# A change to a kernel

A Trainium2 kernel in raw Bass. Each change is traced through the code before it is run; then its result is given, and at the end why.

## The inputs

From the reference program:

~~~python
D_MODEL = 1024
BATCH = 1
SEQ = 1024
DEPTH = 2
GRID_W = 64
Q_BLOCK = 128
HEAD_DIM = 64
EPS = 1e-6
ROPE_THETA = 10000.0
A_HEADS = 8
A_KV_HEADS = 2
A_GROUPS = A_HEADS // A_KV_HEADS
A_Q = A_HEADS * HEAD_DIM
A_KV = A_KV_HEADS * HEAD_DIM
A_OUT = A_Q
B_HEADS = 8
B_NOPE = 64
B_ROPE = 32
B_V = 64
B_Q_LORA = 256
B_KV_LORA = 128
B_OUT = B_HEADS * B_V
C_HEADS = 16
C_KV_HEADS = 4
C_GROUPS = C_HEADS // C_KV_HEADS
C_Q = C_HEADS * HEAD_DIM
C_KV = C_KV_HEADS * HEAD_DIM
WINDOW = 128
EVEN_IN = A_Q + 2 * A_KV + A_OUT + B_Q_LORA + B_KV_LORA + B_ROPE + B_OUT
EVEN_MIX = A_OUT + B_OUT
ODD_IN = C_Q + 2 * C_KV + C_Q
ODD_MIX = C_Q
N_EVEN = (DEPTH + 1) // 2
N_ODD = DEPTH // 2
DEPTH_2 = 1
CHUNK = 64
D_MIX = D_MODEL
D_LRU = D_MIX // 2
LRU_BLOCKS = 8
LRU_BLOCK = D_LRU // LRU_BLOCKS
CONV_WIDTH = 4
LRU_C = 8.0
GLA_HEADS = 4
GLA_DV = (D_MIX - D_LRU) // GLA_HEADS
GLA_DK = GLA_DV // 2
GLA_K = GLA_HEADS * GLA_DK
GLA_V = GLA_HEADS * GLA_DV
GATE_RANK = 16
GATE_TAU = 16.0
def setup_inputs(seed=0):
    out = dict(first_inputs(seed))
    for name, value in second_inputs(seed + 1).items():
        if name != "x":
            out[name + "_2"] = value
    return out
def setup_inputs(seed=0):
    import zlib
    import numpy as np
    out = dict(_drawn_inputs(seed))
    spreads = {}
    factors = {'norm_w': 8.0,
     'a_q_norm': 8.0,
     'a_k_norm': 8.0,
     'b_q_lora_norm': 8.0,
     'b_kv_lora_norm': 8.0,
     'c_sink': 8.0,
     'norm1_2': 2.899,
     'lru_ba_2': 36.326,
     'lru_bi_2': 32.542,
     'gla_b_alpha_2': 8.0,
     'gla_norm_2': 6.818,
     'norm2_2': 4.29,
     'final_norm_2': 7.767,
     'conv_b_2': 3.217}
    for name, (base, spread) in spreads.items():
        noise = np.random.default_rng([zlib.crc32(name.encode()), seed]).standard_normal(out[name].shape)
        drawn = base * np.exp(spread * noise) if base else spread * noise
        out[name] = __import__('jax').numpy.asarray(drawn.astype(out[name].dtype))
    for name, factor in factors.items():
        out[name] = (out[name] * factor).astype(out[name].dtype)
    return out
~~~

## The kernel

This version passes the check below. Parts that the changes do not touch are left out, as marked.

~~~python
from contextlib import ExitStack
import numpy as np
import concourse.bass as bass
from concourse import mybir
F32 = mybir.dt.float32
F32R = mybir.dt.float32r
ALU = mybir.AluOpType
ACT = mybir.ActivationFunctionType
AX_X = mybir.AxisListType.X
P = 128
SEQ = 1024
DM = 1024
TT = SEQ // P
DT = DM // P
HALF = 512
HD = 64
EPS = 1e-6
GRID_W = 64
THETA = 10000.0
A_HEADS, A_KV = 8, 2
B_HEADS, B_NOPE, B_ROPE = 8, 64, 32
B_QL, B_KVL = 256, 128
C_HEADS, C_KV = 16, 4
GLA_HEADS, GLA_K, GLA_V, CHUNK = 4, 256, 512, 64
D_LRU, LRU_BLOCKS = 512, 8
D_FF = 2816
LRU_C = 8.0
GATE_TAU = 16.0
# ... lines 29 to 33 left out
def shape_constants():
# ... lines 35 to 37 left out
    ones = np.ones((P, P), f)
# ... lines 39 to 52 left out
    row, col = tok // GRID_W, tok % GRID_W
# ... lines 54 to 62 left out
    inside = np.tile((tok % CHUNK != 0).astype(f)[None, :], (P, 1))
# ... lines 64 to 71 left out
class Count:
    def __init__(self, nc, ctx, name, owner):
        self.sem = ctx.enter_context(nc.semaphore(name))
# ... lines 75 to 77 left out
    def up(self, instruction):
        instruction.then_inc(self.sem, 1)
    def item(self, t):
        return self.n + t + 1
class Steps:
    def __init__(self, count, i=0, per=0):
        self.c, self.i, self.per, self.k = count, i, per, 0
    def step(self, instruction):
        self.c.up(instruction)
        self.k += 1
        return self.now()
    def before(self):
        return (self.c.sem, self.c.n + self.i * self.per, 0)
    def now(self):
        return (self.c.sem, self.c.n + self.i * self.per + self.k, self.k)
class Body:
# ... lines 94 to 100 left out
    def close(self, rounds=1):
        for s in self.all:
            s.c.n += s.k * rounds
def wait(engine, *tokens):
    last = {}
    for sem, value, rank in tokens:
        if id(sem) not in last or rank > last[id(sem)][2]:
            last[id(sem)] = (sem, value, rank)
    for sem, value, _ in last.values():
        engine.wait_ge(sem, value)
def span(base, i, stride, width=1):
    if isinstance(i, int):
        return slice(base + i * stride, base + i * stride + width)
    return bass.ds(i * stride + base, width)
def build(nc, d, where, per_round):
    pe, act, dve, pool, sp = nc.tensor, nc.scalar, nc.vector, nc.gpsimd, nc.sync
    ctx = ExitStack()
    taken = {}
    with ctx:
# ... lines 120 to 125 left out
        mod_tiles, mod_sum, mod_moved = count("mod_tiles", dve), count("mod_sum", pe), count("mod_moved", act)
# ... lines 127 to 132 left out
        def sb(stack, name, shape, dt=F32, side="left"):
            names[name] = names.get(name, 0) + 1
            return stack.enter_context(nc.sbuf_tensor(f"{name}_{names[name]}", shape, dt, side=side))
        def load(name, dst, src):
            if name not in loads:
                loads[name] = [ctx.enter_context(nc.semaphore(name)), 0]
            sp.dma_start(dst, src).then_inc(loads[name][0], 16)
            loads[name][1] += 16
            return (loads[name][0], loads[name][1], loads[name][1])
        def join(engines=(pe, act, dve, pool, sp)):
            for e in engines:
                for c in counts:
                    e.wait_ge(c.sem, c.n)
        def straight():
            return Body(main)
# ... lines 148 to 164 left out
        ps = ctx.enter_context(nc.psum_tensor("ps", [P, 8, HALF], F32))
        def pair(b, r=slice(0, P)):
            return ps[r, b:b + 2, :].rearrange("p b n -> p (b n)")
# ... lines 168 to 190 left out
        R = Residual()
        MOD = sb(ctx, "MOD", [P, 48])
# ... lines 193 to 195 left out
        IDENT = sb(ctx, "IDENT", [P, P])
        EPSC = sb(ctx, "EPSC", [P, 1])
        ONEC, ZERO = sb(ctx, "ONEC", [P, TT]), sb(ctx, "ZERO", [P, P])
        MS, SR, RC = (sb(ctx, n, [P, TT]) for n in ("MS", "SR", "RC"))
        def const(name):
            a, n = where[name]
            return d["consts"][:, a:a + n]
        got_ident = load("l_ident", IDENT[:, :], const("ident"))
        class Modulation:
# ... lines 205 to 207 left out
            def slice(self, S, layer, i, u):
                t = 2 * i + u
                sp.wait_ge(mod_tiles.sem, mod_tiles.item(t - 2))
                sp.dma_start(self.w[:, u, :, :], d["ada_w"][layer].rearrange("(k p) n -> p k n", p=P)[
                    :, :, span(u * 512, i, 1024, 512)]).then_inc(self.loaded[u], 16)
                dve.wait_ge(self.loaded[u], 16 * i + 16 + 48 * layer)
                dve.wait_ge(mod_sum.sem, mod_sum.item(t - 2))
                before = []
                for k in range(DT):
                    acc, w, c = self.acc[:, u, k % 2, :], self.w[:, u, k, :], CS[:, k:k + 1]
                    if k >= 2:
                        wait(dve, before[k - 2])
                        ins = dve.scalar_tensor_tensor(acc, w, c, acc, ALU.mult, ALU.add)
                    else:
                        ins = dve.tensor_scalar(acc, w, c, None, ALU.mult)
# ... lines 223 to 239 stand in the diff
                S = straight()
                dve.wait_ge(mod_moved.sem, mod_moved.n)
                m, g = MOD[:, 24 * layer:24 * layer + 24], col["ada_b"][:, 24 * layer:24 * layer + 24]
                wait(dve, S.dve.step(dve.tensor_tensor(m, m, g, ALU.add)))
                t = S.dve.step(dve.scalar_tensor_tensor(GS[:, layer, :], MOD[:, 24 * layer + 8:24 * layer + 16], 1.0,
                                                        col["norm_w"][:, 8 * layer:8 * layer + 8], ALU.add, ALU.mult))
                wait(dve, t)
                wait(act, t)
                S.close()
        def start_squares():
            S = straight()
            wait(pe, S.dve.step(dve.memset(R.sq[:, 1, :], 0.0)))
            S.pe.step(pe.matmul(ps[:, 4, 0:TT], ZERO[:, :], ONEC[:, :], start=True, stop=True, skip_group_check=True))
            S.close()
        def square(t, slot, x):
            act.wait_ge(sq_summed.sem, sq_summed.item(t - 1))
            sq_made.up(act.activation(R.sq[:, slot, :], x, ACT.Square))
        def add_squares(t, slot):
            pe.wait_ge(sq_made.sem, sq_made.item(t))
# ... lines 259 to 262 left out
        def squares_beside(S, t, part):
            act.wait_ge(ev_dve.sem, ev_dve.item(t))
            square(t, part[1], R.x[:, tile_of(part), :])
            add_squares(t - 1, 1 - part[1])
        def inverse_rms():
# ... lines 268 to 272 left out
            wait(act, S.dve.step(dve.tensor_scalar(MS[:, :], ps[:, 4, 0:TT], 1.0 / DM, EPS, ALU.mult, ALU.add)))
            wait(dve, S.act.step(act.activation(SR[:, :], MS[:, :], ACT.Sqrt)))
            wait(dve, S.dve.step(dve.reciprocal(RC[:, :], SR[:, :])))
            spread = R.sq[:, 0, :].rearrange("p (t n) -> p t n", t=TT)
            wait(pe, S.dve.step(dve.tensor_copy(spread, RC[:, :].unsqueeze(2).to_broadcast([P, TT, P]))))
# ... lines 278 to 283 left out
        CS = sb(ctx, "CS", [P, DT])
        st = ExitStack()
        with st:
# ... lines 287 to 293 left out
            wait(sp, S.dve.step(dve.memset(PACKB[:, :], 0.0)))
# ... lines 295 to 301 left out
            col = {}
# ... lines 303 to 321 left out
            wait(dve, S.act.step(act.activation(CS[:, :], col["c"], ACT.Silu)))
# ... lines 323 to 326 left out
            left = []
            for f in range(DT):
                b = 2 * (f % 2)
                if f >= 2:
                    wait(pe, left[f - 2])
                for t in range(TT):
                    ins = pe.transpose(pair(b)[:, t * P:(t + 1) * P], XIN[:, t, f * P:(f + 1) * P], IDENT[:, :])
                wait(dve, S.pe.step(ins))
                left.append(S.dve.step(dve.tensor_copy(R.x[:, f, :], pair(b))))
                wait(act, left[-1])
                square(f, f % 2, R.x[:, f, :])
                add_squares(f - 1, 1 - f % 2)
            S.close()
# ... lines 340 to 346 stand in the diff
        def normalize(HH, HL, gain, shift):
            st = ExitStack()
            with st:
                S = straight()
                T1 = sb(st, "T1", [P, 2, SEQ])
                scaled, high, low = {}, {}, {}
                for f in range(DT + 1):
                    if f < DT:
# ... lines 355 to 359 left out
                        high[f] = S.act.step(act.activation(HH[:, f, :], T1[:, f % 2, :], ACT.Identity,
                                                            bias=shift[:, f:f + 1] if shift is not None else 0.0))
# ... lines 362 to 369 left out
        def split(HH, HL, SRC, n):
            S = straight()
            for f in range(n):
                wait(dve, S.act.step(act.activation(HH[:, f, :], SRC[:, f, :], ACT.Copy)))
# ... lines 374 to 380 left out
        def prepare(W, slot, t, i, part, source, kt, m):
            sp.wait_ge(w_low.sem, w_low.item(t - 2))
            pieces = source(W.raw[:, slot, 0:kt, 0:m], part)
            for part_dst, part_src in pieces:
                sp.dma_start(part_dst, part_src).then_inc(w_loaded[slot], 16)
            act.wait_ge(w_loaded[slot], w_loads[slot] + 16 * len(pieces) * (i + 1))
            act.wait_ge(w_used.sem, w_used.item(t - 2))
            w_high.up(act.activation(W.high[:, slot, 0:kt, 0:m], W.raw[:, slot, 0:kt, 0:m], ACT.Copy))
            pool.wait_ge(w_high.sem, w_high.item(t))
# ... lines 390 to 392 left out
        def products(W, slot, t, kt, high, low, m):
            pe.wait_ge(w_high.sem, w_high.item(t))
            pe.wait_ge(w_low.sem, w_low.item(t))
# ... lines 396 to 401 left out
        def project(W, n, source, kt, high, low, epilogue, gone, m=P, then=None, beside=None):
            wait(pe, *[(c.sem, c.n, 0) for c in counts if c.owner is not pe])
# ... lines 404 to 459 left out
        class Rope:
# ... lines 461 to 465 left out
            def epilogue(self, dst, gain=lambda part: 1.0, rows=P):
                r, G, T2 = slice(0, rows), self.G, self.T2
                def run(S, t, part, b):
# ... lines 469 to 476 left out
                    pe.wait_ge(ev_act.sem, ev_act.item(t))
                    wait(pe, *g, *self.done(S))
# ... lines 479 to 487 left out
                    if self.norm:
                        wait(act, m)
                        wait(dve, S.act.step(act.activation(self.RS[r, :], pair(4, r), ACT.Sqrt, scale=1.0 / self.norm,
                                                            bias=EPSC[r, 0:1])))
                        wait(dve, S.dve.step(dve.reciprocal(self.RS[r, :], self.RS[r, :])), a, c)
                        wait(dve, S.dve.step(dve.tensor_tensor(T2[r, :], T2[r, :], G[r, :], ALU.add)))
# ... lines 494 to 500 left out
            def done(self, S):
                return [self.last[1]] if self.last[0] is S else S.before()
        att = ExitStack()
        with att:
            MIX = sb(att, "MIX", [P, DT, SEQ])
# ... lines 506 to 510 left out
            with pr:
# ... lines 512 to 517 left out
                normalize(HH, HL, GS[:, 0, :], MOD[:, 0:8])
                R.leave()
                QKG = sb(pr, "QKG", [P, 5])
                S = straight()
                S.dve.step(dve.tensor_scalar(QKG[:, 0:4], col["a_q_norm"].to_broadcast([P, 4]), HD ** -0.5, None, ALU.mult))
                wait(act, S.dve.step(dve.tensor_copy(QKG[:, 4:5], col["a_k_norm"])))
                S.close()
                from_qk, from_v, from_kr, from_cq = (columns(w_in, E_Q), columns(w_in, E_V), columns(w_in, E_KR, B_ROPE),
                                                     columns(w_in, E_CQ))
                with ExitStack() as mod_st:
# ... lines 528 to 534 stand in the diff
                with tab:
                    cosA, sinA, swapA, blk = (sb(tab, n, [P, where[n][1]]) for n in ("cosA", "sinA", "swapA", "blk64"))
                    for t_, n in ((cosA, "cosA"), (sinA, "sinA"), (swapA, "swapA"), (blk, "blk64")):
                        got = load("l_tabA", t_[:, :], const(n))
                    wait(dve, got)
                    wait(pe, got)
                    rope = Rope(tab, "A", swapA, cosA, sinA, blk, HD)
                    project(W, 5, from_qk, DT, HH, HL,
                            rope.epilogue(lambda part: QKA[:, tile_of(part), :], lambda part: QKG[:, span(part[1], part[0], 2)]),
                            ev_act, then=(from_v, P))
# ... lines 545 to 558 left out
                with tab:
                    cosB, sinB, swapB = (sb(tab, n, [P, where[n][1]]) for n in ("cosB", "sinB", "swapB"))
                    for t_, n in ((cosB, "cosB"), (sinB, "sinB"), (swapB, "swapB")):
                        got = load("l_tabB", t_[:, :], const(n))
                    wait(dve, got)
                    wait(pe, got)
# ... lines 565 to 572 left out
                    wait(dve, S.act.step(act.activation(KRS[32:64, :], KR[0:32, :], ACT.Copy)))
# ... lines 574 to 580 left out
                with tab:
                    LAT, SQ2, RS2 = sb(tab, "LAT", [P, 3, SEQ]), sb(tab, "SQ2", [P, SEQ]), sb(tab, "RS2", [P, SEQ])
                    ones = sb(tab, "ones_l", [P, P])
                    project(W, 3, from_cq, DT, HH, HL, to_sbuf(lambda part: LAT[:, tile_of(part), :]), ev_act)
                    S = straight()
                    wait(pe, S.dve.step(dve.memset(ones[:, :], 1.0)))
                    wait(act, (ev_act.sem, ev_act.n, 0))
                    summed, low = [], []
                    for tiles, gain, HI, LO in (((0, 1), col["q_lora"], CQH, CQL), ((2,), col["kv_lora"], CKH, CKL)):
# ... lines 590 to 597 left out
                        root = S.act.step(act.activation(RS2[:, :], pair(4), ACT.Sqrt, scale=1.0 / (P * len(tiles)),
                                                         bias=EPSC[:, 0:1]))
# ... lines 600 to 683 left out
            def dense_heads(A, S, queries, keys, values, shared_values, mix_tile):
# ... lines 685 to 687 left out
                heads = Heads(S, start, queries, values, s_tok, pv_tok)
# ... lines 689 to 768 left out
            with bt:
# ... lines 770 to 774 left out
                with pr:
# ... lines 776 to 789 left out
                    project(W, 4, nope, 2, CQH, CQL, to_sbuf(lambda part: QN[:, tile_of(part), :], scale=scale), ev_act,
                            then=(ropes, P))
# ... lines 792 to 795 left out
                    UV, UVH, UVL = (sb(pr, n, [P, B_HEADS * HD], dt) for n, dt in (("UV", F32), ("UVH", F32R), ("UVL", F32R)))
                    got = load("l_uv", UV[:, :], d["b_w_uv"][0].rearrange("c h e -> c (h e)"))
# ... lines 798 to 855 left out
        with att:
            MIX = sb(att, "MIX1", [P, DT, SEQ])
            pr = ExitStack()
            with pr:
# ... lines 860 to 872 left out
                project(W, DT, from_gates, DT, HH, HL, to_sbuf(lambda part: MIX[:, tile_of(part), :], ACT.Silu), ev_act,
                        then=(from_q, P))
                project(W, DT, from_q, DT, HH, HL, to_sbuf(lambda part: QC[:, tile_of(part), :], scale=HD ** -0.5), ev_act,
                        then=(from_kv, P))
# ... lines 877 to 887 left out
            with ct:
# ... lines 889 to 891 left out
                AWAY, SLOPE, SINK = sb(ct, "AWAY", [P, WIN]), sb(ct, "SLOPE", [P, C_HEADS]), sb(ct, "SINK", [P, C_HEADS])
# ... lines 893 to 895 left out
                got = load("l_tabC", SINK[:, :], d["c_sink"][0:1, :].to_broadcast([P, C_HEADS]))
# ... lines 897 to 905 left out
                with rounds(C_KV) as (i, S):
# ... lines 907 to 929 left out
                    heads = Heads(S, start, operands, values, s_tok, pv_tok)
                    for s in range(steps + 4):
# ... lines 932 to 979 left out
                        if 3 <= s < steps + 3:
# ... lines 981 to 983 left out
                            wait(pe, h_tok[p], l_tok[p], *heads.vready[p // 8], *([o2_tok[g - 2]] if g >= 2 else []))
# ... lines 985 to 1012 left out
        with ExitStack() as st:
            SCALE = sb(st, "SCALE", [P, SEQ])
            S = straight()
            wait(dve, S.dve.step(dve.tensor_copy(SCALE[:, :], pair(6))))
            wait(pe, S.dve.now())
            S.close()
            start_squares()
            S = straight()
            for f in range(DT):
                y = S.dve.step(dve.scalar_tensor_tensor(R.x[:, f, :], R.x[:, f, :], col["final_norm"][:, f:f + 1], SCALE[:, :],
                                                        ALU.mult, ALU.mult))
                wait(act, y)
                square(f, f % 2, R.x[:, f, :])
                add_squares(f - 1, 1 - f % 2)
            S.close()
            inverse_rms()
            join()
# ... lines 1030 to 1035 stand in the diff
                HH, HL = sb(pr, "HH2", [P, DT, SEQ], F32R), sb(pr, "HL2", [P, DT, SEQ], F32R)
                W = Weights(pr, "s")
                w_in = d["w_in_2"][0]
                from_gates = columns_in_turn(w_in, S_LG, S_G)
# ... lines 1040 to 1045 stand in the diff
                q_scale = (GLA_K // GLA_HEADS) ** -0.5
                def qk_tile(part):
                    return (QG, KG)[part[0]][:, part[1], :]
                from_xv, from_qk = columns_in_turn(w_in, S_LX, S_V), columns(w_in, S_Q)
                from_z = columns(w_in, S_Z + 16 - P)
                gelu, silu = (to_sbuf(lambda part: MIX[:, part[0] + 4 * part[1], :], f) for f in (ACT.Gelu_apprx_tanh, ACT.Silu))
                project(W, 8, from_gates, DT, HH, HL, in_turn(gelu, silu), ev_act, then=(from_xv, P))
                project(W, 8, from_xv, DT, HH, HL, in_turn(to_sbuf(lambda part: LX[:, part[0], 3:SEQ + 3]),
                                                           to_sbuf(lambda part: VG[:, part[0], :])), ev_act, then=(from_qk, P))
# ... lines 1055 to 1229 stand in the diff
            pr = ExitStack()
            with pr:
                MH, ML = sb(pr, "MH2", [P, DT, SEQ], F32R), sb(pr, "ML2", [P, DT, SEQ], F32R)
                W = Weights(pr, "so")
                from_out = columns(d["w_out_2"][0], 0)
                prepare_first(W, from_out, DT)
                split(MH, ML, MIX, DT)
                R.enter_squares()
                start_squares()
                project(W, DT, from_out, DT, MH, ML, add_residual(), ev_dve, beside=squares_beside)
# ... lines 1240 to 1242 left out
        with ff:
# ... lines 1244 to 1255 left out
            def prepare_tile(i, j, nth):
                slot, t, (v, g) = (first + j) % 2, i * tiles_a_round + j, divmod(j % tiles_a_round, 2)
                c0 = g * D_FF + v * P + (2 * P if j == tiles_a_round else 0)
                sp.wait_ge(w_low.sem, w_low.item(t - 2))
                sp.dma_start(W.raw[:, slot, :, :], w1[:, :, span(c0, i, 2 * P, P)]).then_inc(w_loaded[slot], 16)
                act.wait_ge(w_loaded[slot], nth)
                act.wait_ge(w_used.sem, w_used.item(t - 2))
                w_high.up(act.activation(W.high[:, slot, :, :], W.raw[:, slot, :, :], ACT.Copy))
                pool.wait_ge(w_high.sem, w_high.item(t))
# ... lines 1265 to 1268 left out
            with rounds(D_FF // (2 * P)) as (i, S):
                before = S.before()
                wait(sp, before[3])
                sp.dma_start(OW[:, :, :], w2[i]).then_inc(ow_loaded, 16)
                ready = []
                for j in range(tiles_a_round):
# ... lines 1275 to 1278 left out
                    pe.wait_ge(gone.sem, gone.item(2 * i + v - 1))
                    products(W, slot, t, DT, HH, HL, P)
                    if g == 0:
                        act.wait_ge(w_used.sem, w_used.item(t))
# ... lines 1283 to 1303 left out
                def out_products(n, k):
                    cs = slice(n * P, (n + 1) * P)
# ... lines 1306 to 1325 left out
        with ExitStack() as st:
# ... lines 1327 to 1341 left out
            left = []
# ... lines 1343 to 1380 left out
~~~

## The check

Each version is built for the chip and then run in the instruction-level simulator with its race detector on. The run must end, and the outputs must be finite and agree with the reference within bounds. A version can fail by a data race, a semaphore race, a deadlock, NaN or inf, wrong values, a read of memory that it has not written, or a refusal by the build. The simulator fills memory that was never written with NaN and refuses most reads of bytes that still belong to an earlier tile.

## Change 1, to the kernel above

~~~diff
--- before.py
+++ after.py
@@ -223,17 +223,15 @@
                     if k < DT - 1:
                         before.append(S.dve.step(ins))
                 mod_tiles.up(ins)
-                def rest():
-                    pe.wait_ge(mod_tiles.sem, mod_tiles.item(t))
-                    pe.wait_ge(mod_moved.sem, mod_moved.item(t - 2))
-                    for m in range(4):
-                        for h in range(2):
-                            ins = pe.matmul(ps[:, 6 + u, m:m + 1], self.acc[:, u, h, m * P:(m + 1) * P], ONEC[:, 0:1],
-                                            start=(h == 0), stop=(h == 1))
-                    mod_sum.up(ins)
-                    act.wait_ge(mod_sum.sem, mod_sum.item(t))
-                    mod_moved.up(act.activation(MOD[:, span(24 * layer + 4 * u, i, 8, 4)], ps[:, 6 + u, 0:4], ACT.Copy))
-                return rest
+                pe.wait_ge(mod_tiles.sem, mod_tiles.item(t))
+                pe.wait_ge(mod_moved.sem, mod_moved.item(t - 2))
+                for m in range(4):
+                    for h in range(2):
+                        ins = pe.matmul(ps[:, 6 + u, m:m + 1], self.acc[:, u, h, m * P:(m + 1) * P], ONEC[:, 0:1],
+                                        start=(h == 0), stop=(h == 1))
+                mod_sum.up(ins)
+                act.wait_ge(mod_sum.sem, mod_sum.item(t))
+                mod_moved.up(act.activation(MOD[:, span(24 * layer + 4 * u, i, 8, 4)], ps[:, 6 + u, 0:4], ACT.Copy))
             def close(self, layer):
                 for c in (mod_tiles, mod_sum, mod_moved):
                     c.n += 6
@@ -340,7 +338,7 @@
             M = Modulation(st)
             with rounds(3) as (i, S):
                 for u in range(2):
-                    M.slice(S, 0, i, u)()
+                    M.slice(S, 0, i, u)
             M.close(0)
             inverse_rms()
             join()
@@ -528,7 +526,7 @@
                     M = Modulation(mod_st)
                     project(W, 8, from_gates, DT, HH, HL, to_sbuf(lambda part: MIX[:, part[0] + 4 * part[1], :], ACT.Silu),
                             ev_act, then=(from_qk, P),
-                            beside=lambda S, t, part: None if isinstance(t, int) else M.slice(S, 1, *part)())
+                            beside=lambda S, t, part: None if isinstance(t, int) else M.slice(S, 1, *part))
                     M.close(1)
                     join()
                 tab = ExitStack()
@@ -1030,6 +1028,7 @@
         mx = ExitStack()
         with mx:
             MIX = sb(mx, "MIX2", [P, DT, SEQ])
+            SP, NSP = sb(mx, "SP", [P, 8, 4]), sb(mx, "NSP", [P, 3, 4])
             out_st = ExitStack()
             pr = ExitStack()
             with pr:
@@ -1040,6 +1039,27 @@
                 prepare_first(W, from_gates, DT)
                 normalize(HH, HL, col["norm1"], None)
                 R.sq_stack.close()
+                S = straight()
+                def then(ins):
+                    wait(dve, S.dve.step(ins))
+                lam = col["lambda"]
+                wait(act, S.act.step(act.activation(SP[:, 0, :], lam, ACT.Abs)))
+                wait(dve, S.act.step(act.activation(SP[:, 1, :], SP[:, 0, :], ACT.Exp, scale=-1.0)))
+                then(dve.tensor_scalar(SP[:, 2, :], SP[:, 1, :], 2.0, None, ALU.add))
+                then(dve.reciprocal(SP[:, 3, :], SP[:, 2, :]))
+                then(dve.tensor_tensor(SP[:, 4, :], SP[:, 1, :], SP[:, 3, :], ALU.mult))
+                then(dve.tensor_tensor(SP[:, 5, :], SP[:, 4, :], SP[:, 4, :], ALU.mult))
+                terms = 9
+                then(dve.memset(SP[:, 6, :], 1.0 / (2 * terms + 1)))
+                for k in range(terms - 1, -1, -1):
+                    then(dve.tensor_tensor(SP[:, 6, :], SP[:, 6, :], SP[:, 5, :], ALU.mult))
+                    then(dve.tensor_scalar(SP[:, 6, :], SP[:, 6, :], 1.0 / (2 * k + 1), None, ALU.add))
+                then(dve.tensor_tensor(SP[:, 6, :], SP[:, 6, :], SP[:, 4, :], ALU.mult))
+                then(dve.tensor_scalar(SP[:, 7, :], lam, -1.0, 0.0, ALU.mult, ALU.max))
+                then(dve.scalar_tensor_tensor(SP[:, 7, :], SP[:, 6, :], 2.0, SP[:, 7, :], ALU.mult, ALU.add))
+                for j, f in enumerate((-LRU_C, -2 * LRU_C, LRU_C)):
+                    then(dve.tensor_scalar(NSP[:, j, :], SP[:, 7, :], f, None, ALU.mult))
+                S.close()
                 QG, KG, VG = (sb(out_st, n, [P, k, SEQ], side="right") for n, k in (("QG", 2), ("KG", 2), ("VG", 4)))
                 ZT = sb(out_st, "ZT", [P, SEQ], side="right")
                 LX = sb(out_st, "LX", [P, 4, SEQ + 3], side="right")
@@ -1055,175 +1075,219 @@
                 project(W, 4, from_qk, DT, HH, HL, lambda S, t, part, b: to_sbuf(qk_tile, scale=(q_scale, 1.0)[part[0]])(S, t, part, b), ev_act, then=(from_z, P))
                 project(W, 1, from_z, DT, HH, HL, to_sbuf(lambda part: ZT[:, :]), ev_act)
                 join()
-            lr = ExitStack()
-            with lr:
-                BD = sb(lr, "BD", [P, 4, 2, P])
-                CV, RG, IG, AG, E2, TH, HS = (sb(lr, n, [P, SEQ]) for n in ("CV", "RG", "IG", "AG", "E2", "TH", "HS"))
-                SP = sb(lr, "SP", [P, 8, 4])
-                NSP = sb(lr, "NSP", [P, 3, 4])
-                S = straight()
-                z = S.dve.step(dve.memset(BD[:, :, :, :], 0.0))
-                for t in range(4):
-                    S.dve.step(dve.memset(LX[:, t, 0:3], 0.0))
-                wait(sp, z)
-                for j, w in enumerate((d["lru_wa_2"], d["lru_wi_2"])):
-                    for b in range(2):
-                        got = load("l_bd", BD[b * HD:(b + 1) * HD, :, j, b * HD:(b + 1) * HD],
-                                   w[0].rearrange("(t b) i n -> b i t n", b=2)[b])
-                lam = col["lambda"]
-                wait(act, S.act.step(act.activation(SP[:, 0, :], lam, ACT.Abs)))
-                wait(dve, S.act.step(act.activation(SP[:, 1, :], SP[:, 0, :], ACT.Exp, scale=-1.0)))
-                def then(ins):
-                    wait(dve, S.dve.step(ins))
-                then(dve.tensor_scalar(SP[:, 2, :], SP[:, 1, :], 2.0, None, ALU.add))
-                then(dve.reciprocal(SP[:, 3, :], SP[:, 2, :]))
-                then(dve.tensor_tensor(SP[:, 4, :], SP[:, 1, :], SP[:, 3, :], ALU.mult))
-                then(dve.tensor_tensor(SP[:, 5, :], SP[:, 4, :], SP[:, 4, :], ALU.mult))
-                terms = 9
-                then(dve.memset(SP[:, 6, :], 1.0 / (2 * terms + 1)))
-                for k in range(terms - 1, -1, -1):
-                    then(dve.tensor_tensor(SP[:, 6, :], SP[:, 6, :], SP[:, 5, :], ALU.mult))
-                    then(dve.tensor_scalar(SP[:, 6, :], SP[:, 6, :], 1.0 / (2 * k + 1), None, ALU.add))
-                then(dve.tensor_tensor(SP[:, 6, :], SP[:, 6, :], SP[:, 4, :], ALU.mult))
-                then(dve.tensor_scalar(SP[:, 7, :], lam, -1.0, 0.0, ALU.mult, ALU.max))
-                then(dve.scalar_tensor_tensor(SP[:, 7, :], SP[:, 6, :], 2.0, SP[:, 7, :], ALU.mult, ALU.add))
-                for j, f in enumerate((-LRU_C, -2 * LRU_C, LRU_C)):
-                    then(dve.tensor_scalar(NSP[:, j, :], SP[:, 7, :], f, None, ALU.mult))
-                wait(act, S.dve.now())
-                wait(pe, got)
-                mixed = None
-                for t in range(4):
-                    b = 4 * (t % 2)
-                    w = col["conv_w"]
-                    if mixed:
-                        wait(dve, mixed)
-                    then(dve.tensor_scalar(CV[:, :], LX[:, t, 3:SEQ + 3], w[:, 12 + t:13 + t], col["conv_b"][:, t:t + 1],
-                                           ALU.mult, ALU.add))
-                    for j in range(2, -1, -1):
-                        conv = S.dve.step(dve.scalar_tensor_tensor(CV[:, :], LX[:, t, j:SEQ + j], w[:, 4 * j + t:4 * j + t + 1],
-                                                                   CV[:, :], ALU.mult, ALU.add))
-                        wait(dve, conv)
-                    wait(pe, conv)
-                    for j in range(2):
-                        for h in range(2):
-                            ins = pe.matmul(ps[:, b + 2 * j + h, :], BD[:, t, j, :], CV[:, h * HALF:(h + 1) * HALF],
-                                            start=True, stop=True)
-                    wait(act, S.pe.step(ins), conv)
-                    act.activation(RG[:, :], pair(b), ACT.Sigmoid, bias=col["lru_ba"][:, t:t + 1])
-                    r = S.act.step(act.activation(IG[:, :], pair(b + 2), ACT.Sigmoid, bias=col["lru_bi"][:, t:t + 1]))
-                    wait(act, r)
-                    wait(dve, r)
-                    ix = S.dve.step(dve.tensor_tensor(IG[:, :], IG[:, :], CV[:, :], ALU.mult))
-                    act.activation(AG[:, :], RG[:, :], ACT.Exp, scale=NSP[:, 0, t:t + 1])
-                    act.activation(E2[:, :], RG[:, :], ACT.Exp, scale=NSP[:, 1, t:t + 1])
-                    th = S.act.step(act.activation(TH[:, :], RG[:, :], ACT.Tanh, scale=NSP[:, 2, t:t + 1]))
-                    wait(dve, th)
-                    wait(act, S.dve.step(dve.scalar_tensor_tensor(E2[:, :], E2[:, :], 1.0, TH[:, :], ALU.add, ALU.mult)))
-                    wait(dve, ix, S.act.step(act.activation(TH[:, :], E2[:, :], ACT.Sqrt)))
-                    then(dve.tensor_tensor(IG[:, :], IG[:, :], TH[:, :], ALU.mult))
-                    then(dve.tensor_tensor_scan(HS[:, :], AG[:, :], IG[:, :], 0.0, ALU.mult, ALU.add))
-                    mixed = S.dve.step(dve.tensor_tensor(MIX[:, t, :], HS[:, :], MIX[:, t, :], ALU.mult))
-                    wait(act, mixed)
-                S.close()
-                join()
             gl = ExitStack()
             with gl:
+                NCH = SEQ // CHUNK
                 WAL, INS = sb(gl, "WAL", [P, GLA_K]), sb(gl, "INS", [P, SEQ])
                 LA, BC, T3 = (sb(gl, n, [P, SEQ]) for n in ("LA", "BC", "T3"))
-                DEC = sb(gl, "DEC", [P, 2, SEQ // CHUNK])
+                DEC = sb(gl, "DEC", [P, 2, NCH])
                 KDT, VT = sb(gl, "KDT", [P, 2, TT, P]), sb(gl, "VT", [P, TT, GLA_V])
-                SS = sb(gl, "SS", [P, 2, SEQ // CHUNK, P])
-                ones = sb(gl, "ones_g", [P, P])
-                NCH = SEQ // CHUNK
+                SS = sb(gl, "SS", [P, 2, NCH, P])
                 S = straight()
-                def then(ins):
-                    wait(dve, S.dve.step(ins))
-                S.dve.step(dve.memset(ones[:, :], 1.0))
-                wait(sp, S.dve.step(dve.memset(WAL[:, :], 0.0)))
-                load("l_gla", WAL[P - 16:P, :], d["gla_w_alpha_2"][0])
-                got = load("l_gla", INS[:, :], const("inside"))
-                wait(pe, got)
-                wait(dve, got)
-                used = None
-                for f in range(2):
-                    for h in range(2):
-                        ins = pe.matmul(ps[:, h, :], WAL[:, f * P:(f + 1) * P], ZT[:, h * HALF:(h + 1) * HALF], start=True, stop=True)
-                    wait(act, S.pe.step(ins))
-                    if used:
-                        wait(act, used)
-                    z = S.act.step(act.activation(LA[:, :], pair(0), ACT.Identity, bias=col["b_alpha"][:, f:f + 1]))
-                    wait(act, z)
-                    wait(act, S.act.step(act.activation(T3[:, :], LA[:, :], ACT.Abs)))
-                    wait(act, S.act.step(act.activation(T3[:, :], T3[:, :], ACT.Exp, scale=-1.0)))
-                    wait(dve, S.act.step(act.activation(T3[:, :], T3[:, :], ACT.Ln, bias=1.0)))
-                    then(dve.scalar_tensor_tensor(LA[:, :], LA[:, :], 0.0, T3[:, :], ALU.min, ALU.subtract))
-                    bc = S.dve.step(dve.tensor_tensor_scan(BC[:, :], INS[:, :], LA[:, :], 0.0, ALU.mult, ALU.add))
-                    wait(dve, bc)
-                    wait(act, bc)
-                    chunks = BC[:, :].rearrange("p (c t) -> p c t", t=CHUNK)
-                    end = chunks[:, :, CHUNK - 1:CHUNK]
-                    dec = S.act.step(act.activation(DEC[:, f, :].unsqueeze(2), end, ACT.Exp, scale=1.0 / GATE_TAU))
-                    wait(act, S.dve.step(dve.tensor_tensor(T3[:, :].rearrange("p (c t) -> p c t", t=CHUNK),
-                                                           end.to_broadcast([P, NCH, CHUNK]), chunks, ALU.subtract)))
-                    wait(dve, dec, S.act.step(act.activation(T3[:, :], T3[:, :], ACT.Exp, scale=1.0 / GATE_TAU)))
-                    kd = S.dve.step(dve.tensor_tensor(T3[:, :], T3[:, :], KG[:, f, :], ALU.mult))
-                    wait(pe, kd)
-                    for t in range(TT):
-                        ins = pe.transpose(pair(2)[:, t * P:(t + 1) * P], T3[:, t * P:(t + 1) * P], IDENT[:, :])
-                    wait(dve, S.pe.step(ins))
-                    used = S.dve.step(dve.tensor_copy(KDT[:, f, :, :].rearrange("p t n -> p (t n)"), pair(2)))
-                    wait(pe, used)
-                left = []
-                for f in range(4):
-                    b = 4 + 2 * (f % 2)
-                    if f >= 2:
-                        wait(pe, left[f - 2])
-                    for t in range(TT):
-                        ins = pe.transpose(pair(b)[:, t * P:(t + 1) * P], VG[:, f, t * P:(t + 1) * P], IDENT[:, :])
-                    wait(act, S.pe.step(ins))
-                    left.append(S.act.step(act.activation(VT[:, :, f * P:(f + 1) * P], pair(b).rearrange("p (t n) -> p t n", t=TT),
-                                                          ACT.Copy)))
-                wait(pe, left[-1])
-                state_tok = []
-                for c in range(NCH):
-                    r = slice((c % 2) * CHUNK, (c % 2 + 1) * CHUNK)
+                def recurrent_unit(BD, CV, RG, IG, AG, E2):
+                    mixed, w = None, col["conv_w"]
+                    for t in range(4):
+                        if mixed:
+                            wait(dve, mixed)
+                        conv = S.dve.step(dve.tensor_scalar(CV[:, :], LX[:, t, 3:SEQ + 3], w[:, 12 + t:13 + t],
+                                                            col["conv_b"][:, t:t + 1], ALU.mult, ALU.add))
+                        for j in range(2, -1, -1):
+                            yield
+                            wait(dve, conv)
+                            conv = S.dve.step(dve.scalar_tensor_tensor(CV[:, :], LX[:, t, j:SEQ + j], w[:, 4 * j + t:4 * j + t + 1],
+                                                                       CV[:, :], ALU.mult, ALU.add))
+                        yield
+                        wait(pe, conv)
+                        for j in range(2):
+                            for h in range(2):
+                                ins = pe.matmul(ps[:, 2 * j + h, :], BD[:, t, j, :], CV[:, h * HALF:(h + 1) * HALF],
+                                                start=True, stop=True)
+                        m = S.pe.step(ins)
+                        yield
+                        wait(act, m, conv)
+                        r = S.act.step(act.activation(RG[:, :], pair(0), ACT.Sigmoid, bias=col["lru_ba"][:, t:t + 1]))
+                        g = S.act.step(act.activation(IG[:, :], pair(2), ACT.Sigmoid, bias=col["lru_bi"][:, t:t + 1]))
+                        yield
+                        wait(dve, g)
+                        ix = S.dve.step(dve.tensor_tensor(IG[:, :], IG[:, :], CV[:, :], ALU.mult))
+                        wait(act, r)
+                        act.activation(AG[:, :], RG[:, :], ACT.Exp, scale=NSP[:, 0, t:t + 1])
+                        e = S.act.step(act.activation(E2[:, :], RG[:, :], ACT.Exp, scale=NSP[:, 1, t:t + 1]))
+                        yield
+                        wait(act, e)
+                        th = S.act.step(act.activation(RG[:, :], RG[:, :], ACT.Tanh, scale=NSP[:, 2, t:t + 1]))
+                        yield
+                        wait(dve, th)
+                        sq = S.dve.step(dve.scalar_tensor_tensor(E2[:, :], E2[:, :], 1.0, RG[:, :], ALU.add, ALU.mult))
+                        yield
+                        wait(act, sq)
+                        sq = S.act.step(act.activation(RG[:, :], E2[:, :], ACT.Sqrt))
+                        yield
+                        wait(dve, ix, sq)
+                        x = S.dve.step(dve.tensor_tensor(IG[:, :], IG[:, :], RG[:, :], ALU.mult))
+                        yield
+                        wait(dve, x)
+                        h = S.dve.step(dve.tensor_tensor_scan(E2[:, :], AG[:, :], IG[:, :], 0.0, ALU.mult, ALU.add))
+                        yield
+                        wait(dve, h)
+                        mixed = S.dve.step(dve.tensor_tensor(MIX[:, t, :], E2[:, :], MIX[:, t, :], ALU.mult))
+                        wait(act, mixed)
+                def chunk_states():
+                    used = None
                     for f in range(2):
-                        bank = 2 * (c % 2) + f
-                        if c >= 2:
-                            wait(pe, state_tok[2 * (c - 2) + f])
-                        u = S.pe.step(pe.matmul(ps[:, bank, 0:2 * P], KDT[r, f, c // 2, :], VT[r, c // 2, f * 2 * P:(f + 1) * 2 * P],
-                                                start=True, stop=True))
-                        wait(dve, u)
-                        if c:
-                            wait(dve, state_tok[2 * (c - 1) + f])
                         for h in range(2):
-                            hr, hv = slice(h * HD, (h + 1) * HD), slice(h * P, (h + 1) * P)
-                            if c:
-                                ins = dve.scalar_tensor_tensor(SS[hr, f, c, :], SS[hr, f, c - 1, :], DEC[hr, f, c:c + 1],
-                                                               ps[hr, bank, hv], ALU.mult, ALU.add)
-                            else:
-                                ins = dve.tensor_copy(SS[hr, f, c, :], ps[hr, bank, hv])
-                        state_tok.append(S.dve.step(ins))
-                wait(pe, state_tok[-1])
-                done = None
-                for hd in range(GLA_HEADS):
-                    f, h = hd // 2, hd % 2
-                    hr = slice(h * HD, (h + 1) * HD)
-                    if done:
-                        wait(pe, done)
-                        wait(act, done)
+                            ins = pe.matmul(ps[:, 4 + h, :], WAL[:, f * P:(f + 1) * P], ZT[:, h * HALF:(h + 1) * HALF],
+                                            start=True, stop=True)
+                        m = S.pe.step(ins)
+                        yield
+                        wait(act, m, *([used] if used else []))
+                        z = S.act.step(act.activation(LA[:, :], pair(4), ACT.Identity, bias=col["b_alpha"][:, f:f + 1]))
+                        yield
+                        wait(act, z)
+                        a = S.act.step(act.activation(T3[:, :], LA[:, :], ACT.Abs))
+                        yield
+                        wait(act, a)
+                        a = S.act.step(act.activation(T3[:, :], T3[:, :], ACT.Exp, scale=-1.0))
+                        yield
+                        wait(act, a)
+                        a = S.act.step(act.activation(T3[:, :], T3[:, :], ACT.Ln, bias=1.0))
+                        yield
+                        wait(dve, a)
+                        lg = S.dve.step(dve.scalar_tensor_tensor(LA[:, :], LA[:, :], 0.0, T3[:, :], ALU.min, ALU.subtract))
+                        yield
+                        wait(dve, lg)
+                        bc = S.dve.step(dve.tensor_tensor_scan(BC[:, :], INS[:, :], LA[:, :], 0.0, ALU.mult, ALU.add))
+                        yield
+                        wait(dve, bc)
+                        wait(act, bc)
+                        chunks = BC[:, :].rearrange("p (c t) -> p c t", t=CHUNK)
+                        end = chunks[:, :, CHUNK - 1:CHUNK]
+                        dec = S.act.step(act.activation(DEC[:, f, :].unsqueeze(2), end, ACT.Exp, scale=1.0 / GATE_TAU))
+                        left = S.dve.step(dve.tensor_tensor(T3[:, :].rearrange("p (c t) -> p c t", t=CHUNK),
+                                                            end.to_broadcast([P, NCH, CHUNK]), chunks, ALU.subtract))
+                        yield
+                        wait(act, left)
+                        a = S.act.step(act.activation(T3[:, :], T3[:, :], ACT.Exp, scale=1.0 / GATE_TAU))
+                        yield
+                        wait(dve, dec, a)
+                        kd = S.dve.step(dve.tensor_tensor(T3[:, :], T3[:, :], KG[:, f, :], ALU.mult))
+                        yield
+                        wait(pe, kd)
+                        for t in range(TT):
+                            ins = pe.transpose(pair(6)[:, t * P:(t + 1) * P], T3[:, t * P:(t + 1) * P], IDENT[:, :])
+                        m = S.pe.step(ins)
+                        yield
+                        wait(dve, m)
+                        used = S.dve.step(dve.tensor_copy(KDT[:, f, :, :].rearrange("p t n -> p (t n)"), pair(6)))
+                        wait(pe, used)
+                    left = []
+                    for f in range(4):
+                        b = 4 + 2 * (f % 2)
+                        if f >= 2:
+                            wait(pe, left[f - 2])
+                        for t in range(TT):
+                            ins = pe.transpose(pair(b)[:, t * P:(t + 1) * P], VG[:, f, t * P:(t + 1) * P], IDENT[:, :])
+                        m = S.pe.step(ins)
+                        yield
+                        wait(act, m)
+                        left.append(S.act.step(act.activation(VT[:, :, f * P:(f + 1) * P],
+                                                              pair(b).rearrange("p (t n) -> p t n", t=TT), ACT.Copy)))
+                    wait(pe, *left)
+                    state_tok = []
                     for c in range(NCH):
-                        cs = slice(c * CHUNK, (c + 1) * CHUNK)
-                        ins = pe.matmul(pair(4)[:, cs], SS[hr, f, c, :], QG[hr, f, cs], start=True, stop=True)
-                    wait(act, S.pe.step(ins))
-                    wait(pe, S.act.step(act.activation(T3[:, :], pair(4), ACT.Square)))
-                    for m in range(2):
-                        ins = pe.matmul(ps[:, 6 + m, :], ones[:, :], T3[:, m * HALF:(m + 1) * HALF], start=True, stop=True)
-                    wait(act, S.pe.step(ins))
-                    wait(dve, S.act.step(act.activation(LA[:, :], pair(6), ACT.Sqrt, scale=1.0 / P, bias=EPSC[:, 0:1])))
-                    then(dve.reciprocal(LA[:, :], LA[:, :]))
-                    then(dve.scalar_tensor_tensor(BC[:, :], pair(4), col["gla_norm"], LA[:, :], ALU.mult, ALU.mult))
-                    done = S.dve.step(dve.tensor_tensor(MIX[:, 4 + hd, :], BC[:, :], MIX[:, 4 + hd, :], ALU.mult))
+                        r = slice((c % 2) * CHUNK, (c % 2 + 1) * CHUNK)
+                        for f in range(2):
+                            bank = 4 + 2 * (c % 2) + f
+                            if c >= 2:
+                                wait(pe, state_tok[2 * (c - 2) + f])
+                            u = S.pe.step(pe.matmul(ps[:, bank, 0:2 * P], KDT[r, f, c // 2, :], VT[r, c // 2, f * 2 * P:(f + 1) * 2 * P],
+                                                    start=True, stop=True))
+                            wait(dve, u, *([state_tok[2 * (c - 1) + f]] if c else []))
+                            for h in range(2):
+                                hr, hv = slice(h * HD, (h + 1) * HD), slice(h * P, (h + 1) * P)
+                                if c:
+                                    ins = dve.scalar_tensor_tensor(SS[hr, f, c, :], SS[hr, f, c - 1, :], DEC[hr, f, c:c + 1],
+                                                                   ps[hr, bank, hv], ALU.mult, ALU.add)
+                                else:
+                                    ins = dve.tensor_copy(SS[hr, f, c, :], ps[hr, bank, hv])
+                            state_tok.append(S.dve.step(ins))
+                        yield
+                    wait(pe, *state_tok[-2:])
+                def outputs(heads, first_pair, SQ, BC, small):
+                    po, pn, done = first_pair, first_pair + 2, None
+                    for hd in heads:
+                        f, h = hd // 2, hd % 2
+                        hr = slice(h * HD, (h + 1) * HD)
+                        if done:
+                            wait(pe, done)
+                            wait(act, done)
+                        for c in range(NCH):
+                            cs = slice(c * CHUNK, (c + 1) * CHUNK)
+                            ins = pe.matmul(pair(po)[:, cs], SS[hr, f, c, :], QG[hr, f, cs], start=True, stop=True)
+                        m = S.pe.step(ins)
+                        yield
+                        wait(act, m)
+                        q = S.act.step(act.activation(SQ[:, :], pair(po), ACT.Square))
+                        wait(dve, m, *([done] if done else []))
+                        g = S.dve.step(dve.scalar_tensor_tensor(BC[:, :], pair(po), col["gla_norm"], MIX[:, 4 + hd, :],
+                                                                ALU.mult, ALU.mult))
+                        yield
+                        wait(pe, q)
+                        for t in range(TT):
+                            ins = pe.matmul(ps[:, pn, t:t + 1], SQ[:, t * P:(t + 1) * P], ONEC[:, 0:1], start=True, stop=True)
+                        m = S.pe.step(ins)
+                        yield
+                        wait(dve, m)
+                        a = S.dve.step(dve.tensor_scalar(small[:, 0, :], ps[:, pn, 0:TT], 1.0 / P, EPS, ALU.mult, ALU.add))
+                        yield
+                        wait(act, a)
+                        a = S.act.step(act.activation(small[:, 1, :], small[:, 0, :], ACT.Sqrt))
+                        yield
+                        wait(dve, a)
+                        a = S.dve.step(dve.reciprocal(small[:, 2, :], small[:, 1, :]))
+                        wait(dve, a)
+                        spread = SQ[:, :].rearrange("p (t n) -> p t n", t=TT)
+                        a = S.dve.step(dve.tensor_copy(spread, small[:, 2, :].unsqueeze(2).to_broadcast([P, TT, P])))
+                        yield
+                        wait(pe, a)
+                        for t in range(TT):
+                            ins = pe.transpose(pair(pn)[:, t * P:(t + 1) * P], spread[:, t, :], IDENT[:, :])
+                        m = S.pe.step(ins)
+                        yield
+                        wait(dve, m, g)
+                        done = S.dve.step(dve.tensor_tensor(MIX[:, 4 + hd, :], BC[:, :], pair(pn), ALU.mult))
+                        yield
+                def take_turns(*chains):
+                    chains = list(chains)
+                    while chains:
+                        for c in list(chains):
+                            if next(c, chains) is chains:
+                                chains.remove(c)
+                lr = ExitStack()
+                with lr:
+                    BD = sb(lr, "BD", [P, 4, 2, P])
+                    buffers = [sb(lr, n, [P, SEQ]) for n in ("CV", "RG", "IG", "AG", "E2")]
+                    z = S.dve.step(dve.memset(BD[:, :, :, :], 0.0))
+                    wait(sp, z)
+                    for j, w in enumerate((d["lru_wa_2"], d["lru_wi_2"])):
+                        for b in range(2):
+                            got = load("l_bd", BD[b * HD:(b + 1) * HD, :, j, b * HD:(b + 1) * HD],
+                                       w[0].rearrange("(t b) i n -> b i t n", b=2)[b])
+                    for t in range(4):
+                        z = S.dve.step(dve.memset(LX[:, t, 0:3], 0.0))
+                    wait(dve, z)
+                    wait(sp, S.dve.step(dve.memset(WAL[:, :], 0.0)))
+                    load("l_gla", WAL[P - 16:P, :], d["gla_w_alpha_2"][0])
+                    got_gla = load("l_gla", INS[:, :], const("inside"))
+                    wait(pe, got, got_gla)
+                    wait(dve, got_gla)
+                    take_turns(chunk_states(), recurrent_unit(BD, *buffers))
+                    S.close()
+                    join()
+                SQ2, BC2 = sb(gl, "SQ2g", [P, SEQ]), sb(gl, "BC2", [P, SEQ])
+                SM = sb(gl, "SM", [P, 2, 3, TT])
+                S = straight()
+                take_turns(outputs((0, 2), 0, T3, BC, SM[:, 0, :, :]), outputs((1, 3), 4, SQ2, BC2, SM[:, 1, :, :]))
                 S.close()
                 join()
             out_st.close()
~~~

### Trace

1. Hunks in order.
- Modulation: the inner function `rest` becomes inline code; bank 6+u, `mod_tiles`, `mod_sum` and `mod_moved` are untouched, and both callers drop the trailing `()`.
- `SP` [P,8,4] and `NSP` [P,3,4] move to the `mx` stack, above MIX2.
- The softplus series on them moves to just after `normalize` and `R.sq_stack.close()`.
- The recurrent unit and the gated attention become generators: `recurrent_unit` on banks 0-3, `chunk_states` on banks 4-7, taken in turn. TH and HS are gone.
- `outputs` runs as two chains: heads (0,2) on banks 0-3 with T3 and BC, heads (1,3) on banks 4-7 with SQ2g and BC2. The norm goes through [P,8] columns in `SM`, and `ones` is gone.

2. Modulation. Both callers invoked the returned function at once, so the emitted order is the same. Inline, `ins` is rebound only after `mod_tiles.up(ins)`. Nothing changes on any queue.

3. Softplus. Who orders NSP for ScalarE now that `wait(act, S.dve.now())` is gone? Every DVE step is followed by `wait(dve, ...)`, Abs to Exp by `wait(act, ...)`, and `S.close()` adds the steps to the counts. The `join()` after `project(W, 1, from_z, ...)` makes every engine wait for every count. NSP is first read after that join, so it is complete.

4. Space. New peak in `lr`: WAL 1 KiB, INS 4, LA/BC/T3 12, DEC 128 B, KDT 8, VT 16, SS 16, BD 4, five buffers 20; about 81 KiB above MIX2 and the right-hand tiles. The projection phase held HH2 and HL2, 64 KiB, and weight buffers whose indexing implies about 24 KiB, so 88 KiB beside the same tiles. The new phase does not exceed it; the projection itself grows by the 176 bytes of SP and NSP. The base total is in lines left out.

5. Loads. `wait(sp, z)` orders the BD memset before its four DMAs. The WAL memset is waited on by sp before `l_gla`. The two `l_gla` DMAs share a semaphore, but `got_gla` asks for the total of both. pe waits for `got` and `got_gla`, dve for `got_gla`. LX pads: `wait(dve, z)` takes the last memset's token. All initial bytes have a writer.

6. `recurrent_unit`, t=0 then t=1. The bank alternation `b = 4 * (t % 2)` is gone: may the t=1 matmul overwrite banks 0-3 while ScalarE reads? `wait(dve, g)` precedes `ix`, and `wait(dve, ix, sq)` precedes the chain to `mixed`. The t=1 conv follows `wait(dve, mixed)`, and PE waits for that conv. So both sigmoids of t=0 are over; the overwrite is ordered.

7. Reuse of RG and E2. Tanh writes RG in place after `wait(act, e)`; ScalarE is strict FIFO, so the AG Exp before `e` is over too. Sqrt overwrites RG after `sq`, whose DVE instruction read it. The scan overwrites E2 after DVE has waited for the Sqrt that read it. At t=1 the act wait on `mixed` covers AG, RG, IG and E2. CV is rewritten after `mixed`; its PE readers are behind `m`, waited on by act before `g`. t=3 repeats this with no successor.

8. `chunk_states`. f=0: matmuls into banks 4,5; act fills LA and T3; DVE scans to BC; PE transposes into banks 6,7; DVE copies to KDT. f=1: act waits `used`, PE waits `used`, and `dec` has been waited on before `kd`, so BC's act reader is over before the next scan. V transposes: f=0 at 4, f=1 at 6, f=2 waits `left[0]`, f=3 waits `left[1]`; `wait(pe, *left)` keeps the highest rank.

9. States. c=0 uses banks 4,5; c=1 uses 6,7; c=2 waits `state_tok[0]` and `[1]`; c=15 waits tokens 26 and 27. DVE waits `u` and the previous state's token before reading `SS[hr, f, c - 1, :]`. Odd c uses the other row tile, but never in an even c's bank. Banks 0-3 stay with the other chain.

10. Deadlock by interleaving? Each token is made before the `wait` naming it is emitted, so every wait names an instruction already earlier in the emission. `next(c, chains) is chains` is true only at exhaustion. No cycle exists.

11. `outputs`, first trip, hd=0, po=0, pn=2. Sixteen matmuls write columns of banks 0 and 1, and `m` is the last one's token. Then come
`wait(act, m)`, `q = S.act.step(act.activation(SQ[:, :], pair(po), ACT.Square))`,
`wait(dve, m, *([done] if done else []))`, and `g = ... dve.scalar_tensor_tensor(BC[:, :], pair(po), ...)`.
ScalarE and VectorE both read all 128 partitions of banks 0 and 1, released by the same token. Does anything put `g` after `q`, or `q` after `g`? The DVE wait does not name `q`, and `done` is None on the first trip. The act side waits on nothing from `g`. The next line naming `q` is `wait(pe, q)`, and the next naming `g` is before the last multiply; both are later.

12. Is read against read harmless there? The Trainium skill's PSUM page says the opposite: two different engines on one bank and quadrant at once collide, ScalarE read with VectorE read included, and readers mostly get wrong data. The removed version kept them apart: Square, then PE sums, then Sqrt on act, then reciprocal, and only then DVE's read of `pair(4)`. The new early `g` removes that order.

13. Other trips. hd=1 on the second chain has the same pair on banks 4 and 5. hd=2 and hd=3 wait for `done`, which orders them with the previous head but not `q` with `g`. Emission order puts chain A's `q` and `g` before chain B's, on two queues with no cross wait. The overlap is therefore open in all four heads.

14. Rest of `outputs`. The column sums give [128 tokens, 1] per t, and ONEC supplies the right operand. DVE overwrites SQ only after `m` of those sums. The transposes overwrite bank pn after the token that follows the DVE read. `wait(dve, m, g)` precedes the last product. The arithmetic is output × gla_norm × gate × inverse rms, as before, with EPS added before the root. Each instruction has at most one PSUM tensor input. Values and operands hold.

15. Weighing. Allocation, ordering inside the two first chains and the arithmetic close. The one open place is the unordered ScalarE and VectorE read of `pair(po)`, a PSUM bank conflict that needs no unlucky schedule beyond both engines being ready after `m`. The remaining doubt is whether the check counts two reads as a conflict. The forecast is a data race in `outputs`, on banks 0 and 1.

Verdict before the run: it fails with a data race (chance of passing: 42 in 100).

### Result

The version failed with a data race.

~~~text
PsumBankConflict: PSUM bank conflict (core 0): Activation READ(ps) and the earlier DVE READ(ps) both use PSUM bank 0, partitions 0-31, and nothing orders them: the earlier instruction is DVE instruction #1953 and engine Activation is only synchronized with DVE instructions through #1952.
Prior Instruction I-16909 : DVE TensorScalarPtr wait:S[pe]>=920 out=[dt.float32@BC_1_set:[[1024, 128], [1, 1024]]] in=[dt.float32@ps_set:[[4096, 128], [1, 1024]], dt.float32@COLB_1_set+37:[[48, 128], [1, 1]], dt.float32@MIX2_1_set+4096:[[8192, 128], [1, 1024]]] op0=AluOpType.mult reverse0=False op1=AluOpType.mult reverse1=False apply_transpose=False is_tensor_scalar_addr=False is_scalar_tensor_tensor=True is_tensor_tensor_scan=False negate_second_output=False  update:S[dve]++1
Current Instruction I-16907 : ACT Activation wait:S[pe]>=920 out=[dt.float32@T3_1_set:[[1024, 128], [1, 1024]]] in=[dt.float32@ps_set:[[4096, 128], [1, 1024]], 0, 1, 0] func=ActivationFunctionType.Square  update:S[act]++1
~~~

## Trying a fix

Step 11 found this. `I-16907` is `q`, the ScalarE Square, and `I-16909` is `g` into `BC_1`, DVE instruction #1953. Both wait only for `S[pe]>=920` before reading bank 0. A repair needs one edge; DVE waiting for `q` supplies it for every head.

~~~diff
--- before.py
+++ after.py
@@ -1229,5 +1229,5 @@
                         wait(act, m)
                         q = S.act.step(act.activation(SQ[:, :], pair(po), ACT.Square))
-                        wait(dve, m, *([done] if done else []))
+                        wait(dve, m, q, *([done] if done else []))
                         g = S.dve.step(dve.scalar_tensor_tensor(BC[:, :], pair(po), col["gla_norm"], MIX[:, 4 + hd, :],
                                                                 ALU.mult, ALU.mult))
~~~

The token `q` comes from the Square that reads `pair(po)`, so `g` can start its read only after that Square completes, in all four heads and both chains. `q` is emitted before the wait and needs only `m` and earlier work, so no cycle arises. No count or buffer size changes. The remaining risk is a second fault later in `outputs` that this stop hid; its other bank uses, buffer reuse and arithmetic appear ordered and correct. Chance of passing: 91 in 100.

The patched version passed the check.

The run confirms that one edge from `q` to `g` clears the conflict, and the check found no second fault behind it; the patched version was not run on a chip. The patch cures the fault in both chains and gives up the overlap of the two reads within a head. The early `g` stays ahead of the norm. `m` beside `q` is redundant, since `q` already follows `m`. Issuing `g` first and making ScalarE wait for it is another possible place.

## Why change 1 failed

The deciding rule comes from the Trainium skill's PSUM page: two engines on one bank and quadrant at once collide, reads included. Before the change, the chain of Square, sums, Sqrt and reciprocal stood between ScalarE's read and DVE's.

On a chip the readers would be at risk of wrong data whenever the reads overlap (this kernel: not run).

The trace in hindsight. The forecast was right. Steps 11 and 12 decided it, the first by finding both readers released by `m`, the second by applying the read-against-read rule. The result settles the doubt in step 15 over "whether the check counts two reads as a conflict": it does. Recounted, step 9's "Odd c uses the other row tile, but never in an even c's bank" holds, and its tokens 26 and 27 for c=15 are right: 2*(15-2)+f. Step 4 leaned on left-out weight shapes and the left-out base total; the build went through, so space closed. The patched version passed, which agrees with step 14 on the rest of `outputs`.

To carry over. When a change lets a second engine read a PSUM result earlier, check that ScalarE and VectorE reads of the same bank and quadrant are ordered with each other, and not merely both after the matmul.
